# A change to a kernel

A Trainium2 kernel in Tile for eight cores. Each change is traced through the code before it is run; then its result is given, and at the end why.

## The inputs

From the reference program:

~~~python
D_MODEL = 1024
BATCH = 1
SEQ = 1024
DEPTH = 1
D_CONV = D_MODEL
CONV_WIDTH = 3
N_HEADS = 16
HEAD_DIM = 64
D_ATTN = N_HEADS * HEAD_DIM
ATTN_PATTERNS = ((128, 1), (512, 4), (2048, 16))
QB = 128
IN_COLS = 4 * D_CONV + 4 * D_ATTN + 2 * D_MODEL
EPS = 1e-6
kernel_name = "hybrid_gated_shortconv_dilated_alibi_attn"
_drawn_inputs = setup_float32
def setup_float32(seed: int = 0) -> dict:
    key = jax.random.key(0)
    ks = jax.random.split(key, 10)
    f32 = jnp.float32
    x = jax.random.normal(ks[0], (BATCH, SEQ, D_MODEL), f32)
    norm_g = 1.0 + 0.02 * jax.random.normal(ks[1], (DEPTH, D_MODEL), f32)
    w_in = jax.random.normal(ks[2], (DEPTH, D_MODEL, IN_COLS), f32) * D_MODEL ** -0.5
    b_merge = 0.01 * jax.random.normal(ks[3], (DEPTH, 2 * D_MODEL), f32)
    conv_w = jax.random.normal(ks[4], (DEPTH, CONV_WIDTH, D_CONV), f32) * CONV_WIDTH ** -0.5
    w_out_conv = jax.random.normal(ks[5], (DEPTH, D_CONV, D_MODEL), f32) * D_CONV ** -0.5
    w_out_attn = jax.random.normal(ks[6], (DEPTH, D_ATTN, D_MODEL), f32) * D_ATTN ** -0.5
    w_o = jax.random.normal(ks[7], (DEPTH, D_MODEL, D_MODEL), f32) * D_MODEL ** -0.5
    final_g = 1.0 + 0.02 * jax.random.normal(ks[8], (D_MODEL,), f32)
    return {"x": x, "norm_g": norm_g, "w_in": w_in, "b_merge": b_merge,
            "conv_w": conv_w, "w_out_conv": w_out_conv, "w_out_attn": w_out_attn,
            "w_o": w_o, "final_g": final_g}
def setup_float32(seed=0):
    import zlib
    import numpy as np
    out = dict(_drawn_inputs(seed))
    spreads = {}
    factors = {'norm_g': 3.994, 'b_merge': 29.547, 'final_g': 8.952}
    for name, (base, spread) in spreads.items():
        noise = np.random.default_rng([zlib.crc32(name.encode()), seed]).standard_normal(out[name].shape)
        drawn = base * np.exp(spread * noise) if base else spread * noise
        out[name] = __import__('jax').numpy.asarray(drawn.astype(out[name].dtype))
    for name, factor in factors.items():
        out[name] = (out[name] * factor).astype(out[name].dtype)
    return out
def setup_inputs():
    return {k: jnp.asarray(v).astype(jnp.bfloat16) for k, v in setup_float32(0).items()}
~~~

## The kernel

This version passes the check below. Lines that stand in the diff are not repeated here, as marked.

~~~python
import numpy as np
import concourse.bass as bass
from concourse import mybir
from concourse.libnrt import PhysicalAddress
from concourse.replica_groups import get_dma_mask_from_physical
AF = mybir.ActivationFunctionType
ALU = mybir.AluOpType
BF = mybir.dt.bfloat16
F32 = mybir.dt.float32
G8 = [list(range(8))]
EPS = 1e-6
NEG = -1.0e30
# ... lines 13 to 18 stand in the diff
    q = np.arange(128)[:, None]
    j = np.arange(1024)[None, :]
    delta = q + 896 - j
    c = np.zeros(delta.shape, np.int64)
    for window, d in ((128, 1), (512, 4), (2048, 16)):
        c += (delta >= 0) & (delta % d == 0) & (delta <= window)
    logc = np.where(c > 0, np.log(np.maximum(c, 1).astype(np.float64)), NEG).astype(np.float32)
    slopes = np.exp2(-8.0 * np.arange(1, 17) / 16).astype(np.float32)
    sl = np.zeros((128, 16), np.float32)
    sl[:, :] = -slopes[None, :]
    pair = (np.arange(128)[:, None] % 64 == np.arange(128)[None, :] % 64).astype(np.float32)
    return logc, sl, np.eye(128, dtype=np.float32), pair
def kernel(tc, ins, outs):
    nc = tc.nc
    logc_np, sl_np, eye_np, pair_np = _tables()
    logc_d = nc.inline_tensor(logc_np)
    sl_d = nc.inline_tensor(sl_np)
    eye_d = nc.inline_tensor(eye_np)
    pair_d = nc.inline_tensor(pair_np)
    x, w_in = ins["x"][0], ins["w_in"][0]
    out = outs[0][0]
    with (
        tc.sbuf_pool(name="const", bufs=1) as cp,
        tc.sbuf_pool(name="work", bufs=2) as wp,
        tc.psum_pool(name="pp", bufs=2) as pp,
        tc.psum_pool(name="ps", bufs=1) as ps,
    ):
        uh = [cp.tile([128, 8, b - a, 128], BF, name=f"uh{i}") for i, (a, b) in enumerate(PIECES)]
        rb = [cp.tile([128, 8, 64], BF, name=f"rb{i}") for i in range(2)]
        ra = [cp.tile([128, 8, 64], BF, name=f"ra{i}") for i in range(2)]
        rg = [cp.tile([128, 8, 2, 64], BF, name=f"rg{i}") for i in range(2)]
        oa = cp.tile([128, 8, 512], BF, name="oa")
        od = nc.dram_tensor("o_all", [512, 1024], BF)[:, :]
        xd = nc.dram_tensor("x_all", [1024, 1024], BF)[:, :]
        with tc.collective(
            replica_groups=G8,
            shared_outs=[t[:] for t in (*uh, *rb, *ra, *rg, oa)] + [xd, od],
            sems=18,
        ) as cc:
            with tc.manual_schedule():
                _body(tc, nc, cc, cp, wp, pp, ps, ins, x, w_in, out, eye_d, pair_d, sl_d, logc_d, uh, rb, ra, rg, oa, xd, od)
def _body(tc, nc, cc, cp, wp, pp, ps, ins, x, w_in, out, eye_d, pair_d, sl_d, logc_d, uh, rb, ra, rg, oa, xd, od):
    xo = cp.tile([128, 1024], BF, name="xo")
    nc.sync.dma_start(out=xo[:, 0:512], in_=x[:, 0:512])
    nc.scalar.dma_start(out=xo[:, 512:1024], in_=x[:, 512:1024])
    eye = cp.tile([128, 128], F32, name="eye")
    nc.scalar.dma_start(out=eye[:], in_=eye_d[:, :])
    mhalf = cp.tile([128, 1], F32, name="mhalf")
    nc.vector.memset(mhalf[:], -0.5)
    epst = cp.tile([128, 1], F32, name="epst")
    nc.vector.memset(epst[:], EPS)
    tiny = cp.tile([128, 1], F32, name="tiny")
    nc.scalar.activation(tiny[:], mhalf[:], AF.Sqrt, scale=-1.0)
    grow = cp.tile([8, 128], BF, name="grow")
    nc.scalar.dma_start(out=grow[:], in_=ins["norm_g"][0].rearrange("(k p) -> k p", k=8))
    warm = cp.tile([128, 512], BF, name="warm")
    nc.gpsimd.memset(warm[:], 0.0)
    pid = nc.sync.partition_id()
    wvz = cp.tile([128, 8, 256], BF, name="wvz")
    wst = {g: cp.tile([128, 8, 128], BF, name=f"w{g}")[:] for g in (0, 1, 2, 3, 4, 5, 8, 9)}
    wst[6] = wvz[:, :, 0:128]
    wst[7] = wvz[:, :, 128:256]
    def load_w(g):
        return nc.sync.dma_start(
            out=wst[g],
            in_=w_in[:, bass.ds(pid * 128 + g * 1024, 128)].rearrange("(k p) c -> p k c", p=128),
        )
    load_w(4)
    load_w(5)
    idn = cp.tile([128, 128], BF, name="idn")
    nc.vector.tensor_copy(idn[:], eye[:])
    xr = cp.tile([128, 1024], BF, name="xr")
    pair = cp.tile([128, 128], F32, name="pair")
    wps = pp.tile([128, 512], F32, name="mm")
    def warm_up(n):
        for _ in range(n):
            nc.tensor.matmul(wps[:], warm[:, 0:128], warm[:], start=True, stop=True)
    ss = cp.tile([128, 2], F32, name="ss")
    rs = cp.tile([128, 1], F32, name="rs")
    junk = wp.tile([128, 1024], BF, name="junk", tag="p0")
    warm_up(4)
    nc.scalar.activation(junk[:, 0:512], xo[:, 0:512], AF.Square, scale=1.0 / 32, accum_out=ss[:, 0:1])
    nc.vector.tensor_tensor_reduce(
        junk[:, 512:1024], xo[:, 512:1024], xo[:, 512:1024], 1.0 / 1024, 0.0, ALU.mult, ALU.add, ss[:, 1:2]
    )
    nc.vector.tensor_scalar(ss[:, 1:2], ss[:, 1:2], EPS, None, ALU.add)
    nc.scalar.activation(rs[:], ss[:, 0:1], AF.Sqrt, bias=ss[:, 1:2])
    nc.vector.reciprocal(rs[:], rs[:])
    gps = ps.tile([128, 8], BF, name="o")
    nc.tensor.transpose(gps[:], grow[:], idn[0:8, 0:8])
    gf = cp.tile([128, 8], F32, name="gf")
    nc.scalar.copy(gf[:], gps[:])
    warm_up(2)
    xs = cp.tile([128, 1024], BF, name="xs")
    tps, uss = [], []
    for j, (k0, k1) in enumerate(PIECES):
        cs = slice(k0 * 128, k1 * 128)
        nc.vector.tensor_scalar(xs[:, cs], xo[:, cs], rs[:], None, ALU.mult)
    for j, (k0, k1) in enumerate(PIECES):
        tp = ps.tile([128, k1 - k0, 128], BF, name=("pt", "s0", "s1", "o", "pt")[j])
        us = cp.tile([128, k1 - k0, 128], BF, name=f"us{j}")
        for k in range(k0, k1):
            nc.tensor.transpose(tp[:, k - k0, :], xs[:, k * 128 : (k + 1) * 128], idn[:])
        warm_up(1 if j < 4 else 3)
        for k in range(k0, k1):
            if j in (2, 4):
                nc.vector.tensor_scalar(us[:, k - k0, :], tp[:, k - k0, :], gf[:, k : k + 1], None, ALU.mult)
            else:
                nc.scalar.activation(us[:, k - k0, :], tp[:, k - k0, :], AF.Copy, scale=gf[:, k : k + 1])
        sem = cc.sems[j] if j < 4 else cc.sems[16]
        inc = cc.remote_dma_broadcast_einops(uh[j][:], us[:], remote_sem=sem, repeat="R p k s -> S p R k s")
        cc.wait_inc(sem, inc, acquire=[uh[j][:]])
        if j == 2:
            nc.gpsimd.memset(wvz[:, 0:1, 0:2], 0.0)
            load_w(6)
        if j == 4:
            nc.gpsimd.memset(wvz[:, 0:1, 128:130], 0.0)
            load_w(7)
    nsl = cp.tile([128, 2], F32, name="nsl")
    nc.sync.dma_start(out=nsl[:], in_=sl_d[:, bass.ds(pid * 2, 2)])
    logc = cp.tile([128, 1024], F32, name="logc")
    nc.sync.dma_start(out=logc[:], in_=logc_d[:, :])
    load_w(2)
    load_w(0)
    cw = cp.tile([128, 3], BF, name="cw")
    nc.sync.dma_start(out=cw[:], in_=ins["conv_w"][0].rearrange("t p -> p t"))
    load_w(3)
    load_w(1)
    bm = cp.tile([128, 2], BF, name="bm")
    for t in range(2):
        nc.sync.dma_start(
            out=bm[:, t : t + 1],
            in_=ins["b_merge"][0][bass.ds(pid * 128 + t * 1024, 128)].rearrange("(p o) -> p o", o=1),
        )
    load_w(8)
    load_w(9)
    wo = []
    for n in ("w_out_attn", "w_out_conv", "w_o"):
        t = cp.tile([128, 8, 1024], BF, name=n)
        nc.sync.dma_start(out=t[:], in_=ins[n][0].rearrange("(k p) e -> p k e", p=128))
        wo.append(t)
    woa, woc, wof = wo
    fg = cp.tile([128, 512], BF, name="fg", tag="g")
    for e in range(2):
        nc.sync.dma_start(
            out=fg[e * 64 : (e + 1) * 64, :],
            in_=ins["final_g"][e * 512 : (e + 1) * 512].unsqueeze(0).broadcast_to((64, 512)),
        )
    nc.sync.dma_start(out=pair[:], in_=pair_d[:, :])
    delta = wp.tile([128, 1024], F32, name="lg0")
    nc.gpsimd.iota(delta[:], [[-1, 1024]], base=896, channel_multiplier=1, allow_small_or_imprecise_dtypes=True)
# ... lines 170 to 175 stand in the diff
    pk = ps.tile([128, 1024], F32, name="s1")
    for k0, k1 in PIECES:
# ... lines 178 to 333 stand in the diff
            ogT[:, hf * 4 : hf * 4 + 4, :].rearrange("p a b -> p (a b)"),
            remote_sem=cc.sems[4 + hf],
# ... lines 336 to 475 stand in the diff
        return next(i for i, (r0, r1) in enumerate(GROUPS) if r0 <= r < r1)
    def chip_core(pa, rank):
        cores = (PhysicalAddress.from_phys(pa.phys - pa.phys % 8 + i, pa.node_id) for i in range(8))
        return next(c for c in cores if c.to_logical() % 8 == rank)
    def mask_of(src, dst):
        return 0xFFFF if src.phys == dst.phys else get_dma_mask_from_physical(src.phys, dst.phys)
    for arm in tc.SwitchCoreId([mybir.EngineType.Pool], n=128):
        me = arm.logical % 8
        dst = chip_core(arm.pa, 0)
        cc.remote_dma(
            land(me),
            yo1[:],
            remote_sem=cc.sems[11 + group_of(me)],
            pid=dst.pnc,
            routing_id=dst.rid,
            dma_engine_mask=mask_of(arm.pa, dst),
        )
        if me == 0:
            for i, (r0, r1) in enumerate(GROUPS):
                n = sum(mask_of(chip_core(arm.pa, r), dst).bit_count() for r in range(r0, r1))
                cc.wait_inc(cc.sems[11 + i], n, acquire=[od[r0 * 64 : r1 * 64, :]])
    with tc.If(pid == 0):
        for e in range(2):
            nc.sync.dma_start(
                out=out[0:512, e * 512 : (e + 1) * 512].rearrange("(r p) c -> p r c", p=64),
                in_=oa[e * 64 : (e + 1) * 64, :, :],
            )
        for r0, r1 in GROUPS:
            nc.sync.dma_start(out=out[512 + r0 * 64 : 512 + r1 * 64, :], in_=od[r0 * 64 : r1 * 64, :])
~~~

## The check

Each version is built for the chip and then run in the instruction-level simulator with its race detector on. The run must end, and the outputs must be finite and agree with the reference within bounds. A version can fail by a data race, a semaphore race, a deadlock, NaN or inf, wrong values, a read of memory that it has not written, or a refusal by the build. The simulator fills memory that was never written with NaN and refuses most reads of bytes that still belong to an earlier tile. Tile gives a tile its slot at its first write; tiles of one tag take their slots in the order in which the code first writes them, while other ready work may be reordered; a deadlock over slots is found when the kernel is built. The race detector takes semaphore waits and drains, with what follows from them, as order. Queue order serves between TensorE's matmuls and transposes, except in the row-tile case below; on another engine it does not order a compute instruction's write after an earlier compute instruction's read, whatever the distance. It also counts as data races, when nothing orders them, two engines on one PSUM bank and 32-partition quadrant, reads included; two matmuls from different row tiles of one tiling mode into one bank and quadrant; and two Pool instructions in which different Q7 cores both read or both write the same 16 partitions, the cores being counted from each operand's start partition. A wait on an engine's compute instruction covers its earlier compute instructions. Most reads of SBUF or PSUM bytes last written under another tensor's name are refused, padding included.

## Change 1, to the kernel above

~~~diff
--- before.py
+++ after.py
@@ -13,6 +13,56 @@
 GROUPS = ((0, 2), (2, 4), (4, 6), (6, 7), (7, 8))
 PIECES = ((0, 1), (1, 2), (2, 4), (4, 6), (6, 8))
 ALL = ("core_a", "core_b", "hbm")
+ORDER = (3, 2, 1, 0, 7, 6, 5, 4)
+ARRIVE = {6: 14.4, 7: 16.0, 2: 19.0, 0: 20.5, 3: 22.1, 1: 23.6, 8: 25.2, 9: 26.6}
+LAT = 0.13
+class Op:
+    pass
+class Sched:
+    def __init__(self, slots):
+        self.ops, self.free = [], {r: [0.0] * n for r, n in slots.items()}
+    def op(self, eng, dur, fn, deps=(), at=0.0, prio=0.0, acq=(), rel=()):
+        o = Op()
+        o.eng, o.dur, o.fn, o.at, o.prio, o.acq, o.rel = eng, dur, fn, at, prio, acq, list(rel)
+        o.deps = [d for d in deps if d is not None]
+        o.n, o.end = len(self.ops), None
+        self.ops.append(o)
+        return o
+    def hold(self, slot, o):
+        self.free[slot].pop()
+        o.rel.append(slot)
+    def emit(self, clock):
+        todo = list(self.ops)
+        while todo:
+            best = None
+            for eng, now in clock.items():
+                ready = []
+                for o in todo:
+                    if o.eng != eng or any(d.end is None for d in o.deps) or any(not self.free[r] for r in o.acq):
+                        continue
+                    t = max([o.at] + [d.end + (LAT if d.eng != eng else 0.0) for d in o.deps])
+                    t = max([t] + [min(self.free[r]) + LAT for r in o.acq])
+                    ready.append((t, o))
+                if not ready:
+                    continue
+                first = min(t for t, _ in ready)
+                start = max(first, now if eng != "NET" else 0.0)
+                _, _, t, o = min((o.prio, o.n, t, o) for t, o in ready if t <= start + 1e-9)
+                start = max(t, start)
+                if best is None or (start, o.n) < best[:2]:
+                    best = (start, o.n, o)
+            start, _, o = best
+            for r in o.acq:
+                self.free[r].remove(min(self.free[r]))
+            o.end = start + o.dur
+            if o.eng != "NET":
+                clock[o.eng] = o.end
+            for r in o.rel:
+                self.free[r].append(o.end)
+            todo.remove(o)
+            if o.fn is not None:
+                o.fn()
+        return clock
 def input_shard_spec():
     return {"conv_w": (None, None, ALL), "x": (None, ALL, None)}
 def _tables():
@@ -170,6 +220,10 @@
     def ut(k, r0, r1):
         j = next(j for j, (a, b) in enumerate(PIECES) if a <= k < b)
         return uh[j][:, r0:r1, k - PIECES[j][0], :]
+    sc = Sched({"s0": 1, "s1": 1, "pt": 1, "o": 1, "mm": 2})
+    op = sc.op
+    def psum(tag, shape, dt=F32):
+        return (pp if tag == "mm" else ps).tile(shape, dt, name=tag)
     qT = cp.tile([128, 1024], BF, name="qT")
     kT = cp.tile([128, 1024], BF, name="kT")
     pq = ps.tile([128, 1024], F32, name="s0")
@@ -178,156 +232,280 @@
         for p, g in ((pq, 4), (pk, 5)):
             for hf in range(2):
                 for k in range(k0, k1):
-                    last_qk = nc.tensor.matmul(
+                    nc.tensor.matmul(
                         p[:, hf * 512 : (hf + 1) * 512],
                         wst[g][:, k, :],
                         ut(k, hf * 4, hf * 4 + 4),
                         start=k == 0,
                         stop=k == 7,
                     )
-    for hf in range(2):
+    def qk_evict(hf):
         hc = slice(hf * 512, (hf + 1) * 512)
-        nc.vector.tensor_copy(kT[:, hc], pk[:, hc])
-        nc.scalar.activation(qT[:, hc], pq[:, hc], AF.Copy, scale=0.125)
+        return (
+            op("DVE", 0.6, lambda: nc.vector.tensor_copy(kT[:, hc], pk[:, hc]), at=15.9),
+            op("ACT", 0.48, lambda: nc.scalar.activation(qT[:, hc], pq[:, hc], AF.Copy, scale=0.125), at=15.0),
+        )
+    ev0, ev1 = qk_evict(0), qk_evict(1)
+    sc.hold("s0", ev1[1])
+    sc.hold("s1", ev1[0])
     vb = cp.tile([128, 8, 128], BF, name="vb")
     sz = cp.tile([128, 8, 128], BF, name="sz")
-    def seq_unit(w, i0, evict):
+    expset = op("ACT", 1.3, None, deps=[ev0[1], ev1[1]])
+    def seq_unit(w, i0, at, prio):
         box = []
-        def half(j0):
-            if j0 == 0:
-                box.append(pp.tile([128, 4, 128], F32, name="mm"))
-            for j in range(j0, j0 + 2):
-                for k in range(8):
-                    nc.tensor.matmul(
-                        box[0][:, j, :],
-                        ut(k, i0 + j, i0 + j + 1).rearrange("p r s -> p (r s)"),
-                        w[:, k, :],
-                        start=k == 0,
-                        stop=k == 7,
-                    )
-            if j0 == 2:
-                evict(box[0], i0)
-        return [lambda: half(0), lambda: half(2)]
-    def v_evict(p, i0):
-        nc.vector.tensor_copy(vb[:, i0 : i0 + 4, :], p[:])
-    def za_evict(p, i0):
-        th = wp.tile([128, 4, 128], BF, name="th", tag="th3")
-        nc.scalar.activation(th[:], p[:], AF.Tanh, scale=0.5)
-        nc.vector.scalar_tensor_tensor(sz[:, i0 : i0 + 4, :], th[:], 1.0, p[:], ALU.add, ALU.mult)
-    def unit(g, hf, evict):
+        def part(j):
+            if j == 0:
+                box.append(psum("mm", [128, 4, 128]))
+            for k in range(8):
+                nc.tensor.matmul(
+                    box[0][:, j, :],
+                    ut(k, i0 + j, i0 + j + 1).rearrange("p r s -> p (r s)"),
+                    w[:, k, :],
+                    start=k == 0,
+                    stop=k == 7,
+                )
+        last = None
+        for j in range(4):
+            last = op("PE", 0.5, lambda j=j: part(j), deps=[last], at=at, prio=prio, acq=["mm"] if j == 0 else [])
+        return last, box
+    def unit(g, hf, prio):
         box = []
-        def half(k0):
+        def part(k0):
             if k0 == 0:
-                box.append(pp.tile([128, 512], F32, name="mm"))
-            for k in range(k0, k0 + 4):
+                box.append(psum("mm", [128, 512]))
+            for k in range(k0, k0 + 2):
                 nc.tensor.matmul(
                     box[0][:], wst[g][:, k, :], ut(k, hf * 4, hf * 4 + 4), start=k == 0, stop=k == 7
                 )
-            if k0 == 4:
-                evict(box[0])
-        return [lambda: half(0), lambda: half(4)]
+        last = None
+        for k0 in range(0, 8, 2):
+            last = op(
+                "PE", 0.5, lambda k0=k0: part(k0), deps=[last], at=ARRIVE[g], prio=prio, acq=["mm"] if k0 == 0 else []
+            )
+        return last, box
+    v_done = {}
+    sz_done = {}
+    def v_unit(i0):
+        pe, box = seq_unit(wst[6], i0, ARRIVE[6], 1)
+        v_done[i0] = op("DVE", 0.6, lambda: nc.vector.tensor_copy(vb[:, i0 : i0 + 4, :], box[0][:]), deps=[pe], rel=["mm"], prio=1)
+    def za_unit(i0, prio):
+        pe, box = seq_unit(wst[7], i0, ARRIVE[7], prio)
+        th = []
+        def tanh():
+            th.append(wp.tile([128, 4, 128], BF, name="th", tag="th3"))
+            nc.scalar.activation(th[0][:], box[0][:], AF.Tanh, scale=0.5)
+        t = op("ACT", 0.48, tanh, deps=[pe, expset], prio=prio)
+        sz_done[i0] = op(
+            "DVE",
+            0.6,
+            lambda: nc.vector.scalar_tensor_tensor(sz[:, i0 : i0 + 4, :], th[0][:], 1.0, box[0][:], ALU.add, ALU.mult),
+            deps=[t],
+            rel=["mm"],
+            prio=prio,
+        )
+    v_unit(0)
+    v_unit(4)
+    za_unit(0, 3)
+    za_unit(4, 30)
+    bias = [None, None]
+    def make_bias(h):
+        bias[h] = cp.tile([128, 1024], F32, name=f"bias{h}")
+        nc.vector.scalar_tensor_tensor(bias[h][:], delta[:], nsl[:, h : h + 1], logc[:], ALU.mult, ALU.add)
+    b_done = [op("DVE", 1.2, lambda h=h: make_bias(h), at=17.5, prio=2) for h in range(2)]
     u = cp.tile([128, 1026], BF, name="u")
     nc.gpsimd.memset(u[:, 0:2], 0.0)
     cwf = cp.tile([128, 3], F32, name="cwf")
+    cw_done = op("DVE", 0.07, lambda: nc.vector.tensor_copy(cwf[:], cw[:]), at=21.0, prio=29)
     bmh = cp.tile([128, 2], F32, name="bmh")
-    def conv_units(hf):
+    bm_done = op("DVE", 0.07, lambda: nc.vector.tensor_scalar(bmh[:], bm[:], 0.5, None, ALU.mult), at=25.0, prio=29)
+    recv = {}
+    u_done = []
+    def conv(hf, prio):
         b0 = hf * 512
-        box = {}
-        def e_cg(p):
-            box["cgs"] = wp.tile([128, 512], BF, name="cgs")
-            nc.scalar.copy(box["cgs"][:], p[:])
-        def e_xc(p):
-            nc.vector.tensor_tensor(u[:, 2 + b0 : 514 + b0], p[:], box["cgs"][:], ALU.mult)
-            box["cv"] = wp.tile([128, 512], F32, name="cv")
-            nc.gpsimd.tensor_scalar(box["cv"][:], u[:, b0 : b0 + 512], cwf[:, 0:1], None, ALU.mult)
-        def e_zc(p):
-            cv = box["cv"]
-            th2 = wp.tile([128, 512], F32, name="th2")
-            nc.scalar.activation(th2[:], p[:], AF.Tanh, scale=0.5)
-            for t in (1, 2):
-                nc.vector.scalar_tensor_tensor(
-                    cv[:], u[:, b0 + t : b0 + t + 512], cwf[:, t : t + 1], cv[:], ALU.mult, ALU.add
-                )
-            box["szc"] = wp.tile([128, 512], F32, name="szc")
-            nc.vector.scalar_tensor_tensor(box["szc"][:], th2[:], 1.0, p[:], ALU.add, ALU.mult)
-        def e_bg(p):
-            cv = box["cv"]
-            nc.vector.scalar_tensor_tensor(cv[:], box["szc"][:], 0.5, cv[:], ALU.mult, ALU.mult)
-            sa = cp.tile([128, 512], BF, name=f"sa{hf}")
-            nc.vector.tensor_tensor(sa[:], p[:], cv[:], ALU.mult)
+        cgs, cv, th2, szc = [], [], [], []
+        def e_cg():
+            cgs.append(wp.tile([128, 512], BF, name="cgs"))
+            nc.scalar.copy(cgs[0][:], bcg[0][:])
+        def e_xc():
+            nc.vector.tensor_tensor(u[:, 2 + b0 : 514 + b0], bxc[0][:], cgs[0][:], ALU.mult)
+        def tap0():
+            cv.append(wp.tile([128, 512], F32, name="cv"))
+            nc.gpsimd.tensor_scalar(cv[0][:], u[:, b0 : b0 + 512], cwf[:, 0:1], None, ALU.mult)
+        def tap(t):
+            nc.vector.scalar_tensor_tensor(
+                cv[0][:], u[:, b0 + t : b0 + t + 512], cwf[:, t : t + 1], cv[0][:], ALU.mult, ALU.add
+            )
+        def e_th():
+            th2.append(wp.tile([128, 512], F32, name="th2"))
+            nc.scalar.activation(th2[0][:], bzc[0][:], AF.Tanh, scale=0.5)
+        def e_zc():
+            szc.append(wp.tile([128, 512], F32, name="szc"))
+            nc.vector.scalar_tensor_tensor(szc[0][:], th2[0][:], 1.0, bzc[0][:], ALU.add, ALU.mult)
+        def e_cv():
+            nc.vector.scalar_tensor_tensor(cv[0][:], szc[0][:], 0.5, cv[0][:], ALU.mult, ALU.mult)
+        sa = cp.tile([128, 512], BF, name=f"sa{hf}")
+        def e_bg():
+            nc.vector.tensor_tensor(sa[:], bbg[0][:], cv[0][:], ALU.mult)
+        def send():
             inc = cc.remote_dma_broadcast_einops(
                 ra[hf][:], sa[:], remote_sem=cc.sems[6 + hf], rearrange="R p (S s) -> S p R s"
             )
             cc.wait_inc(cc.sems[6 + hf], inc, acquire=[ra[hf][:]])
-        return unit(2, hf, e_cg) + unit(0, hf, e_xc) + unit(3, hf, e_zc) + unit(1, hf, e_bg)
-    def gate_units(hf):
+        pcg, bcg = unit(2, hf, prio)
+        o1 = op("ACT", 0.48, e_cg, deps=[pcg, expset], rel=["mm"], prio=prio)
+        pxc, bxc = unit(0, hf, prio)
+        o2 = op("DVE", 0.6, e_xc, deps=[pxc, o1, *u_done], rel=["mm"], prio=prio)
+        u_done.append(o2)
+        o3 = op("POOL", 0.7, tap0, deps=[o2, cw_done], prio=prio)
+        o4 = op("DVE", 0.66, lambda: tap(1), deps=[o3], prio=prio + 1)
+        o5 = op("DVE", 0.66, lambda: tap(2), deps=[o4], prio=prio + 1)
+        pzc, bzc = unit(3, hf, prio)
+        o6 = op("ACT", 0.48, e_th, deps=[pzc, expset], prio=prio)
+        o7 = op("DVE", 0.6, e_zc, deps=[o6], rel=["mm"], prio=prio)
+        o8 = op("DVE", 0.6, e_cv, deps=[o7, o5], prio=prio)
+        pbg, bbg = unit(1, hf, prio)
+        o9 = op("DVE", 0.6, e_bg, deps=[pbg, o8], rel=["mm"], prio=prio)
+        o10 = op("POOL", 0.2, send, deps=[o9], prio=prio)
+        recv["a", hf] = op("NET", 3.0, None, deps=[o10])
+    tanhs = []
+    def gates(hf, prio):
         sg = cp.tile([128, 8, 2, 64], BF, name=f"sg{hf}")
-        def evict(t, p):
-            th3 = wp.tile([128, 512], BF, name="th3")
-            nc.scalar.activation(th3[:], p[:], AF.Tanh, bias=bmh[:, t : t + 1], scale=0.5)
-            nc.vector.tensor_scalar(
-                sg[:, :, t, :], th3[:].rearrange("p (a b) -> p a b", a=8), 0.5, 0.5, ALU.mult, ALU.add
-            )
-            if t == 0:
-                inc = cc.remote_dma_broadcast_einops(
-                    rg[hf][:].rearrange("p r t s -> p r (t s)"),
-                    sg[:].rearrange("p r t s -> p r (t s)"),
-                    remote_sem=cc.sems[8 + hf],
-                    rearrange="R p S s -> S p R s",
+        done = []
+        for t in (1, 0):
+            pe, box = unit(8 + t, hf, prio)
+            th3 = []
+            def tanh(t=t, th3=th3, box=box):
+                th3.append(wp.tile([128, 512], BF, name="th3"))
+                nc.scalar.activation(th3[0][:], box[0][:], AF.Tanh, bias=bmh[:, t : t + 1], scale=0.5)
+            def fin(t=t, th3=th3):
+                nc.vector.tensor_scalar(
+                    sg[:, :, t, :], th3[0][:].rearrange("p (a b) -> p a b", a=8), 0.5, 0.5, ALU.mult, ALU.add
                 )
-                cc.wait_inc(cc.sems[8 + hf], inc, acquire=[rg[hf][:]])
-        return unit(9, hf, lambda p: evict(1, p)) + unit(8, hf, lambda p: evict(0, p))
+            o1 = op("ACT", 0.48, tanh, deps=[pe, expset, bm_done], rel=["mm"], prio=prio)
+            tanhs.append(o1)
+            done.append(op("DVE", 0.3, fin, deps=[o1], prio=prio))
+        def send():
+            inc = cc.remote_dma_broadcast_einops(
+                rg[hf][:].rearrange("p r t s -> p r (t s)"),
+                sg[:].rearrange("p r t s -> p r (t s)"),
+                remote_sem=cc.sems[8 + hf],
+                rearrange="R p S s -> S p R s",
+            )
+            cc.wait_inc(cc.sems[8 + hf], inc, acquire=[rg[hf][:]])
+        recv["g", hf] = op("NET", 3.0, None, deps=[op("POOL", 0.2, send, deps=done, prio=prio)])
     ogT = cp.tile([128, 8, 128], BF, name="ogT")
-    st = {}
-    def qk(qb):
+    ogs = {0: [], 1: []}
+    def attend(qb, prio):
         n = (qb + 1) * 128
-        for c0 in range(0, n, 512):
-            for h in range(2):
-                hs = slice(h * 64, (h + 1) * 64)
-                if c0 == 0:
-                    st["s", h] = ps.tile([128, 1024], F32, name=f"s{h}")
-                c1 = min(c0 + 512, n)
-                nc.tensor.matmul(
-                    st["s", h][:, c0:c1], qT[hs, qb * 128 : n], kT[hs, c0:c1], start=True, stop=True
+        i0 = qb // 4 * 4
+        s, p, pts = [None, None], [None, None], [None, None]
+        st = {}
+        def qk():
+            for c0 in range(0, n, 512):
+                for h in range(2):
+                    hs = slice(h * 64, (h + 1) * 64)
+                    if c0 == 0:
+                        s[h] = psum(f"s{h}", [128, 1024])
+                    c1 = min(c0 + 512, n)
+                    nc.tensor.matmul(s[h][:, c0:c1], qT[hs, qb * 128 : n], kT[hs, c0:c1], start=True, stop=True)
+        def mx(h):
+            st["lg", h] = wp.tile([128, 1024], F32, name=f"lg{h}")
+            st["m", h] = wp.tile([128, 1], F32, name=f"m{h}")
+            nc.vector.tensor_tensor_reduce(
+                st["lg", h][:, :n],
+                s[h][:, :n],
+                bias[h][:, 896 - qb * 128 : 1024],
+                -1.0,
+                3.0e38,
+                ALU.add,
+                ALU.min,
+                st["m", h][:],
+            )
+        def ex(h):
+            p[h] = wp.tile([128, 1024], BF, name=f"p{h}")
+            st["den", h] = wp.tile([128, 1], F32, name=f"den{h}")
+            nc.scalar.activation(
+                p[h][:, :n], st["lg", h][:, :n], AF.Exp, bias=st["m", h][:], scale=-1.0, accum_out=st["den", h][:]
+            )
+        def rd(h):
+            st["rden", h] = wp.tile([128, 1], F32, name=f"rden{h}")
+            nc.vector.reciprocal(st["rden", h][:], st["den", h][:])
+        def tr(h):
+            st["pt", h] = psum("pt", [128, 1024], BF)
+            for kb in range(qb + 1):
+                ks = slice(kb * 128, (kb + 1) * 128)
+                nc.tensor.transpose(st["pt", h][:, ks], p[h][:, ks], idn[:])
+        def cpy(h):
+            pts[h] = wp.tile([128, 1024], BF, name=f"pts{h}")
+            (nc.vector.tensor_copy, nc.scalar.copy)[h](pts[h][:, :n], st["pt", h][:, :n])
+        def pv(h):
+            if h == 0:
+                st["o"] = psum("o", [128, 128])
+            hs = slice(h * 64, (h + 1) * 64)
+            for kb in range(qb + 1):
+                ks = slice(kb * 128, (kb + 1) * 128)
+                nc.tensor.matmul(st["o"][:, hs], pts[h][:, ks], vb[:, kb, hs], start=kb == 0, stop=kb == qb)
+        def scale(h):
+            if h == 0:
+                st["og"] = wp.tile([128, 128], BF, name="og")
+            hs = slice(h * 64, (h + 1) * 64)
+            nc.vector.scalar_tensor_tensor(
+                st["og"][:, hs], st["o"][:, hs], st["rden", h][:], sz[:, qb, hs], ALU.mult, ALU.mult
+            )
+        def out_t():
+            st["ot"] = psum("o", [128, 128], BF)
+            nc.tensor.transpose(st["ot"][:], st["og"][:], idn[:])
+        def out_c():
+            nc.scalar.activation(ogT[:, qb, :], st["ot"][:], AF.Copy, scale=0.5)
+        k = n / 1024
+        o_qk = op("PE", 0.1 + 0.5 * k, qk, deps=[*ev0, *ev1], prio=prio, acq=["s0", "s1"])
+        o_ex, o_rd, o_pv = [], [], []
+        o_mx = [
+            op("DVE", 0.07 + 1.07 * k, lambda h=h: mx(h), deps=[o_qk, b_done[h]], prio=prio, rel=[f"s{h}"])
+            for h in range(2)
+        ]
+        o_cp = []
+        for h in range(2):
+            o_ex.append(op("ACT", 0.28 + 0.85 * k, lambda h=h: ex(h), deps=[o_mx[h], expset], prio=prio))
+            o_rd.append(op("DVE", 0.08, lambda h=h: rd(h), deps=[o_ex[h]], prio=prio))
+            o_tr = op("PE", 0.1 + 0.55 * k, lambda h=h: tr(h), deps=[o_ex[h]], prio=prio, acq=["pt"])
+            o_cp.append(
+                op(
+                    ("DVE", "ACT")[h],
+                    (0.07 + 0.53 * k, 0.06 + 0.85 * k)[h],
+                    lambda h=h: cpy(h),
+                    deps=[o_tr],
+                    prio=prio,
+                    rel=["pt"],
                 )
-    def soft(qb, h):
-        n = (qb + 1) * 128
-        lg = wp.tile([128, 1024], F32, name=f"lg{h}")
-        m = wp.tile([128, 1], F32, name=f"m{h}")
-        nc.vector.tensor_tensor_reduce(
-            lg[:, :n], st["s", h][:, :n], bias[h][:, 896 - qb * 128 : 1024], -1.0, 3.0e38, ALU.add, ALU.min, m[:]
-        )
-        p = wp.tile([128, 1024], BF, name=f"p{h}")
-        den = wp.tile([128, 1], F32, name=f"den{h}")
-        nc.scalar.activation(p[:, :n], lg[:, :n], AF.Exp, bias=m[:], scale=-1.0, accum_out=den[:])
-        st["p", qb, h], st["den", qb, h] = p, den
-    def tr(qb, h):
-        n = (qb + 1) * 128
-        p = st["p", qb, h]
-        pt = ps.tile([128, 1024], BF, name="pt")
-        for kb in range(qb + 1):
-            ks = slice(kb * 128, (kb + 1) * 128)
-            nc.tensor.transpose(pt[:, ks], p[:, ks], idn[:])
-        pts = wp.tile([128, 1024], BF, name=f"pts{h}")
-        (nc.vector.tensor_copy, nc.scalar.copy)[h](pts[:, :n], pt[:, :n])
-        st["pts", h] = pts
-    def pv(qb, h):
-        if h == 0:
-            st["o"] = ps.tile([128, 128], F32, name="o")
-            st["og"] = wp.tile([128, 128], BF, name="og")
-        hs = slice(h * 64, (h + 1) * 64)
-        for kb in range(qb + 1):
-            ks = slice(kb * 128, (kb + 1) * 128)
-            nc.tensor.matmul(st["o"][:, hs], st["pts", h][:, ks], vb[:, kb, hs], start=kb == 0, stop=kb == qb)
-    def og_scale(qb, h):
-        hs = slice(h * 64, (h + 1) * 64)
-        rden = wp.tile([128, 1], F32, name=f"rden{h}")
-        nc.vector.reciprocal(rden[:], st["den", qb, h][:])
-        nc.vector.scalar_tensor_tensor(st["og"][:, hs], st["o"][:, hs], rden[:], sz[:, qb, hs], ALU.mult, ALU.mult)
-    def og_out(qb):
-        ot = ps.tile([128, 128], BF, name="o")
-        nc.tensor.transpose(ot[:], st["og"][:], idn[:])
-        nc.scalar.activation(ogT[:, qb, :], ot[:], AF.Copy, scale=0.5)
+            )
+        for h in range(2):
+            o_pv.append(
+                op(
+                    "PE",
+                    0.05 + 0.35 * k,
+                    lambda h=h: pv(h),
+                    deps=[o_cp[h], v_done[0], v_done[i0], *o_pv],
+                    prio=prio,
+                    acq=["o"] if h == 0 else [],
+                )
+            )
+        o_sc = []
+        for h in range(2):
+            o_sc.append(
+                op(
+                    "DVE",
+                    0.2,
+                    lambda h=h: scale(h),
+                    deps=[o_rd[h], o_pv[1], sz_done[i0], *o_sc],
+                    prio=prio,
+                    rel=["o"] if h == 1 else [],
+                )
+            )
+        o_t = op("PE", 0.1, out_t, deps=o_sc, prio=prio - 0.5, acq=["o"])
+        ogs[qb // 4].append(op("ACT", 0.16, out_c, deps=[o_t], prio=prio - 0.5, rel=["o"]))
+    for i, qb in enumerate(ORDER):
+        attend(qb, 4 + i)
     def send_attn(hf):
         inc = cc.remote_dma_broadcast_einops(
             rb[hf][:],
@@ -336,140 +514,131 @@
             rearrange="R p (S s) -> S p R s",
         )
         cc.wait_inc(cc.sems[4 + hf], inc, acquire=[rb[hf][:]])
-    def tail_tile(shape, tag):
-        return pp.tile(shape, F32, name="mm") if tag is None else ps.tile(shape, F32, name=tag)
+    for hf in range(2):
+        o1 = op("POOL", 0.2, lambda hf=hf: send_attn(hf), deps=ogs[hf], prio=0)
+        recv["b", hf] = op("NET", 3.0, None, deps=[o1])
+        if hf == 0:
+            sent_a = o1
+    def send_x():
+        inc = cc.remote_dma_broadcast_einops(xd, xo[:], remote_sem=cc.sems[17], repeat="R p f -> S (R p) f")
+        cc.wait_inc(cc.sems[17], inc, acquire=[xd])
+        for h in range(2):
+            nc.sync.dma_start(out=xr[h * 64 : (h + 1) * 64, :], in_=xd[bass.ds(pid * 64 + h * 512, 64), :])
+    recv["x"] = op("NET", 9.0, None, deps=[op("POOL", 0.2, send_x, deps=[sent_a], prio=0, at=45.0)])
+    conv(0, 40)
+    gates(0, 45)
+    conv(1, 50)
+    gates(1, 55)
     mgs, gas = {}, {}
-    def y_units(hf, tags):
-        def piece(w, src, t, c, tag):
-            y = tail_tile([128, 4, 64], tag)
-            for m_ in range(c, c + 4):
+    def y_piece(hf, w, src, t, c, tag, deps, at, prio):
+        box = []
+        def part(m0):
+            if m0 == c:
+                box.append(psum(tag, [128, 4, 64]))
+            for m_ in range(m0, m0 + 2):
                 for k in range(8):
                     nc.tensor.matmul(
-                        y[:, m_ - c, :], w[:, k, m_ * 128 : (m_ + 1) * 128], src[:, k, :], start=k == 0, stop=k == 7
+                        box[0][:, m_ - c, :],
+                        w[:, k, m_ * 128 : (m_ + 1) * 128],
+                        src[:, k, :],
+                        start=k == 0,
+                        stop=k == 7,
                     )
+        def gate():
             g = cp.tile([128, 4, 64], F32, name=f"g{t}{c}")
-            nc.vector.tensor_tensor(g[:], y[:], rg[hf][:, c : c + 4, t, :], ALU.mult)
+            nc.vector.tensor_tensor(g[:], box[0][:], rg[hf][:, c : c + 4, t, :], ALU.mult)
             if t == 1:
-                gas[c] = g
+                gas[hf, c] = g
             else:
-                mgs[c] = cp.tile([128, 4, 64], BF, name=f"mg{c}")
-                nc.vector.tensor_tensor(mgs[c][:], gas[c][:], g[:], ALU.add)
-        return [
-            lambda: piece(woa, rb[hf], 1, 0, tags[0]),
-            lambda: piece(woa, rb[hf], 1, 4, tags[1]),
-            lambda: piece(woc, ra[hf], 0, 0, tags[2]),
-            lambda: piece(woc, ra[hf], 0, 4, tags[3]),
-        ]
-    def z_rows(hf, tz):
+                gas[hf, c, 0] = g
+        def merge():
+            mgs[hf, c] = cp.tile([128, 4, 64], BF, name=f"mg{c}")
+            nc.vector.tensor_tensor(mgs[hf, c][:], gas[hf, c][:], gas[hf, c, 0][:], ALU.add)
+        o1 = op("PE", 0.55, lambda: part(c), deps=deps, at=at, prio=prio, acq=[tag])
+        o2 = op("PE", 0.55, lambda: part(c + 2), deps=[o1], prio=prio)
+        o3 = op("DVE", 0.34, gate, deps=[o2, recv["g", hf]], prio=prio, rel=[tag])
+        return op("DVE", 0.34, merge, deps=[o3], prio=prio) if t == 0 else o3
+    def y_rows(hf, tags, prio, before):
+        a0 = y_piece(hf, woa, rb[hf], 1, 0, tags[0], [recv["b", hf], *before], 32.9, prio)
+        a1 = y_piece(hf, woa, rb[hf], 1, 4, tags[1], [recv["b", hf], a0], 32.9, prio)
+        c0 = y_piece(hf, woc, ra[hf], 0, 0, tags[2], [recv["a", hf], a0], 39.2, prio)
+        c1 = y_piece(hf, woc, ra[hf], 0, 4, tags[3], [recv["a", hf], a1], 39.2, prio)
+        return c0, c1
+    def z_rows(hf, tz, tp, mdone, prio):
         fs = cp.tile([128, 2], F32, name="fs")
         zg = cp.tile([128, 512], F32, name="zg")
-        pf = ps.tile([128, 1], F32, name="s0" if hf else "o")
+        sq, zs = [], []
         for c, (c0, c1) in enumerate(((0, 384), (384, 512))):
-            z = tail_tile([128, c1 - c0], tz[c])
-            for e in range(2):
-                nc.tensor.matmul(
-                    z[e * 64 : (e + 1) * 64, :],
-                    idn[:, hf * 64 : (hf + 1) * 64],
-                    xr[:, e * 512 + c0 : e * 512 + c1],
-                    start=True,
-                    stop=False,
-                )
-            for k in range(8):
-                for e in range(2):
-                    nc.tensor.matmul(
-                        z[e * 64 : (e + 1) * 64, :],
-                        mgs[k // 4 * 4][:, k % 4, :],
-                        wof[:, k, e * 512 + c0 : e * 512 + c1],
-                        start=False,
-                        stop=k == 7,
-                    )
-            junk2 = wp.tile([128, c1 - c0], BF, name="junk2", tag="th3")
-            nc.scalar.activation(junk2[:], z[:], AF.Square, scale=1.0 / 32, accum_out=fs[:, c : c + 1])
-            nc.vector.tensor_tensor(zg[:, c0:c1], z[:], fg[:, c0:c1], ALU.mult)
-            nc.tensor.matmul(pf[:], pair[:], fs[:, c : c + 1], start=c == 0, stop=c == 1)
+            box = []
+            def part(h, c=c, c0=c0, c1=c1, box=box):
+                if h == 0:
+                    box.append(psum(tz[c], [128, c1 - c0]))
+                    for e in range(2):
+                        nc.tensor.matmul(
+                            box[0][e * 64 : (e + 1) * 64, :],
+                            idn[:, hf * 64 : (hf + 1) * 64],
+                            xr[:, e * 512 + c0 : e * 512 + c1],
+                            start=True,
+                            stop=False,
+                        )
+                for k in range(h * 4, h * 4 + 4):
+                    for e in range(2):
+                        nc.tensor.matmul(
+                            box[0][e * 64 : (e + 1) * 64, :],
+                            mgs[hf, k // 4 * 4][:, k % 4, :],
+                            wof[:, k, e * 512 + c0 : e * 512 + c1],
+                            start=False,
+                            stop=k == 7,
+                        )
+            def square(c=c, c0=c0, c1=c1, box=box):
+                junk2 = wp.tile([128, c1 - c0], BF, name="junk2", tag="th3")
+                nc.scalar.activation(junk2[:], box[0][:], AF.Square, scale=1.0 / 32, accum_out=fs[:, c : c + 1])
+            def weigh(c=c, c0=c0, c1=c1, box=box):
+                nc.vector.tensor_tensor(zg[:, c0:c1], box[0][:], fg[:, c0:c1], ALU.mult)
+            d = 0.1 + (c1 - c0) / 384 * 0.9
+            o1 = op("PE", d, lambda f=part: f(0), deps=[mdone[0], recv["x"], *zs], at=45.5, prio=prio + c, acq=[tz[c]])
+            o2 = op("PE", d, lambda f=part: f(1), deps=[o1, mdone[1]], prio=prio + c)
+            zs = [o2]
+            sq.append(op("ACT", 0.2 + (c1 - c0) / 1000, square, deps=[o2], prio=prio))
+            zw = op("DVE", 0.1 + (c1 - c0) / 1000, weigh, deps=[o2, sq[-1]], prio=prio, rel=[tz[c]])
+        pf = []
+        def pairs():
+            pf.append(psum(tp, [128, 1]))
+            for c in range(2):
+                nc.tensor.matmul(pf[0][:], pair[:], fs[:, c : c + 1], start=c == 0, stop=c == 1)
         fr = cp.tile([128, 1], F32, name="fr")
-        if hf == 0:
-            fe = cp.tile([128, 1], F32, name="fe")
-            nc.vector.tensor_scalar(fe[:], pf[:], EPS, None, ALU.add)
-            nc.gpsimd.tensor_tensor(fr[:], fe[:], mhalf[:], ALU.pow)
-        else:
-            nc.scalar.activation(fr[:], pf[:], AF.Sqrt, bias=epst[:])
-            nc.vector.reciprocal(fr[:], fr[:])
         yo = cp.tile([128, 512], BF, name=f"yo{hf}")
-        nc.vector.tensor_scalar(yo[:, 0:320], zg[:, 0:320], fr[:], None, ALU.mult)
-        nc.scalar.activation(yo[:, 320:512], zg[:, 320:512], AF.Copy, scale=fr[:])
-        return yo
-    fills = []
-    def fill(n):
-        for _ in range(min(n, len(fills))):
-            fills.pop(0)()
-    def run(*us):
-        for f in us:
-            f()
-    v0 = seq_unit(wst[6], 0, v_evict)
-    v1 = seq_unit(wst[6], 4, v_evict)
-    za0 = seq_unit(wst[7], 0, za_evict)
-    za1 = seq_unit(wst[7], 4, za_evict)
-    run(*v0)
-    bias = []
-    def make_bias(h):
-        b = cp.tile([128, 1024], F32, name=f"bias{h}")
-        nc.vector.scalar_tensor_tensor(b[:], delta[:], nsl[:, h : h + 1], logc[:], ALU.mult, ALU.add)
-        bias.append(b)
-    run(*v1)
-    make_bias(0)
-    make_bias(1)
-    nc.vector.tensor_copy(cwf[:], cw[:])
-    order = [3, 2, 1, 0, 7, 6, 5, 4]
-    qk(order[0])
-    soft(order[0], 0)
-    soft(order[0], 1)
-    run(*za0)
-    fills += za1 + conv_units(0) + gate_units(0) + conv_units(1)
-    steps = {3: (1, 1, 1, 0), 2: (1, 1, 1, 0), 1: (1, 1, 0, 0), 0: (1, 1, 0, 0)}
-    for i, qb in enumerate(order):
-        nxt = order[i + 1] if i < 7 else None
-        n1, n2, n3, n4 = steps.get(qb, (1, 1, 1, 1))
-        if qb == 2:
-            nc.vector.tensor_scalar(bmh[:], bm[:], 0.5, None, ALU.mult)
-        fill(n1)
-        if nxt is not None:
-            qk(nxt)
-        tr(qb, 0)
-        if nxt is not None:
-            soft(nxt, 0)
-        fill(n2)
-        tr(qb, 1)
-        pv(qb, 0)
-        if nxt is not None:
-            soft(nxt, 1)
-        og_scale(qb, 0)
-        fill(n3)
-        pv(qb, 1)
-        og_scale(qb, 1)
-        fill(n4)
-        og_out(qb)
-        if qb == 0:
-            send_attn(0)
-            inc = cc.remote_dma_broadcast_einops(
-                xd, xo[:], remote_sem=cc.sems[17], repeat="R p f -> S (R p) f"
-            )
-            cc.wait_inc(cc.sems[17], inc, acquire=[xd])
-            for h in range(2):
-                nc.sync.dma_start(out=xr[h * 64 : (h + 1) * 64, :], in_=xd[bass.ds(pid * 64 + h * 512, 64), :])
-        if qb == 5:
-            fills += y_units(0, (None, None, None, None))
-    send_attn(1)
-    fill(len(fills))
-    gb = gate_units(1)
-    run(*gb[:2])
-    yo0 = z_rows(0, (None, None))
-    inc = cc.remote_dma_broadcast_einops(oa[:], yo0[:], remote_sem=cc.sems[10], repeat="R p f -> S p R f")
-    cc.wait_inc(cc.sems[10], inc, acquire=[oa[:]])
-    run(*gb[2:])
-    nc.scalar.activation(tiny[:], mhalf[:], AF.Sqrt, scale=-1.0)
-    run(*y_units(1, ("s0", "s1", "pt", "o")))
-    yo1 = z_rows(1, (None, None))
+        def root():
+            if hf == 0:
+                fe = cp.tile([128, 1], F32, name="fe")
+                nc.vector.tensor_scalar(fe[:], pf[0][:], EPS, None, ALU.add)
+                nc.gpsimd.tensor_tensor(fr[:], fe[:], mhalf[:], ALU.pow)
+            else:
+                nc.scalar.activation(fr[:], pf[0][:], AF.Sqrt, bias=epst[:])
+                nc.vector.reciprocal(fr[:], fr[:])
+        o_p = op("PE", 0.6, pairs, deps=sq, prio=prio, acq=[tp])
+        o_r = op("DVE", 0.1, root, deps=[o_p], prio=prio, rel=[tp])
+        o_n = op("NET", 0.8, None, deps=[o_r])
+        oy1 = op(
+            "DVE", 0.25, lambda: nc.vector.tensor_scalar(yo[:, 0:320], zg[:, 0:320], fr[:], None, ALU.mult), deps=[o_n, zw], prio=prio
+        )
+        oy2 = op(
+            "ACT", 0.25, lambda: nc.scalar.activation(yo[:, 320:512], zg[:, 320:512], AF.Copy, scale=fr[:]), deps=[o_n, zw], prio=prio
+        )
+        return yo, [oy1, oy2]
+    m0 = y_rows(0, ["mm"] * 4, 60, [])
+    yo0, y0_done = z_rows(0, ["mm"] * 2, "o", m0, 70)
+    def send_a():
+        inc = cc.remote_dma_broadcast_einops(oa[:], yo0[:], remote_sem=cc.sems[10], repeat="R p f -> S p R f")
+        cc.wait_inc(cc.sems[10], inc, acquire=[oa[:]])
+    a_sent = op("POOL", 0.2, send_a, deps=y0_done, prio=70)
+    sq_set = op(
+        "ACT", 1.3, lambda: nc.scalar.activation(tiny[:], mhalf[:], AF.Sqrt, scale=-1.0), deps=[*tanhs, *ogs[1]], prio=59
+    )
+    m1 = y_rows(1, ["s0", "s1", "pt", "o"], 65, [])
+    yo1, y1_done = z_rows(1, ["mm"] * 2, "s0", m1, 80)
+    op("POOL", 0.0, None, deps=[*y1_done, a_sent, sq_set])
+    sc.emit({"PE": 15.9, "DVE": 15.0, "ACT": 15.0, "POOL": 15.0, "NET": 0.0})
     def land(r):
         return od[r * 64 : r * 64 + 64, :].rearrange("p (e c) -> e p c", e=2)
     def group_of(r):
~~~

### Trace

1. The diff by hunk.
 - Hunk 1 adds `ORDER`, `ARRIVE` and `Sched`, a build-time list scheduler.
 - Hunk 2 makes the table of slot counts s0, s1, pt, o: 1, mm: 2.
 - Hunk 3 turns projections, conv, gates and attention into `op` closures over tags mm, s0, s1, pt, o, lg, m, p, den, rden, pts, og, cgs, cv, th2, szc, th3.
 - Hunk 4 does the same for the sends on sems 4, 5, 10 and 17, y and z rows.

2. What `emit` guarantees. An op is emitted only when each `d.end` is set and each `acq` slot is in `free`. `free` grows only when an op with that `rel` is emitted. So every PSUM tile's last accessor precedes, in code order, the tile of its tag that takes its slot, provided `rel` sits on the last accessor.
 - s0: `mx(0)` releases and is the only reader. pt: `cpy`. o: `scale(1)`, with `scale(0)` ordered by `*o_sc`. mm in za: `sz_done`, after tanh. mm in z: `weigh`, which depends on `square`.
 - The held s0 and s1 are released by ev1. ev0 has the same `at` and a lower `n`, so it goes first.
 - `wps` is last used before `emit`.
 - Banks: s0 2, s1 2, pt 1, o 1, mm 2 = 8. It fits.

3. Can the slot model stall and leave `best` None? First parts of mm units depend on nothing but `at`. Conv is 40/50, gates 45/55, y(0) 60. An early conv(1) cg unit (at 19.0) may pass conv(0) xc (20.5), but `e_cg` frees its slot without xc. `e_xc(1)` needs `e_xc(0)`; both units become ready at 20.5 and prio 40 is taken first. y(0) tiles need `recv["g",0]`, and the prio 45 units take slots before prio 60. y(1) needs `recv["b",1]`, so all attention has released s0, s1, pt and o. No stall appears.

4. Missing data edges? A read emitted before its write would be a read of unwritten memory.
 - vb: `deps=[o_cp[h], v_done[0], v_done[i0], ...]`; for qb=7, blocks 0 to 7 are covered. sz: `sz_done[i0]`. bias: `b_done[h]`.
 - u: hf 1 reads columns 512 onward, of which 512 and 513 come from hf 0; `*u_done` orders them.
 - cwf: tap0 has `cw_done`, and the later taps follow it. bmh: `bm_done`.
 - ogT: `deps=ogs[hf]`, filled by the eight `attend` calls before that line runs.
 - xr: `recv["x"]` follows `send_x`. mgs: `mdone[0]` before k 0..3, `mdone[1]` before k 4..7. fs: `deps=sq`. zg: `zw` is the c=1 weigh; the c=0 weigh stands earlier on DVE.
 - Closures bind `c`, `h`, `t`, `box` by default arguments. All closed.

5. PSUM groups cut into parts. z has two groups, on partitions 0-63 and 64-127 of one bank. The Trainium skill's PSUM page says `first_mm` clears the bank only on the written quadrants, so the halves do not disturb each other. In "o", pv(1) starts after pv(0) has ended, so cleared bits cost nothing; scale(0) now waits for `o_pv[1]`, keeping VectorE off that bank while TensorE writes. y groups run one after another.

6. Work tags with two slots, outside the model. lg0 holds delta, then qb 3, then qb 2. The third needs both `make_bias`; qk(2) needs s1 from `mx(1)` of qb 3, which needs `b_done[1]`. p0: junk, qb 3, qb 2; junk ended early. m, den, p, pts: a third generation needs the attention two blocks back to lag; ex and tr of the older block have lower prio and are ready sooner. rden at qb 5 needs scale(7), hence `sz_done[4]`, prio 30 but ready from 16.0 with mm free before conv. cgs, cv, th2 and szc have only two users. th3: a third tanh comes about two units (4 us) after the first; its `fin` would have to starve on DVE that long. Attention leaves DVE gaps, so this is unlikely, not impossible.

7. Tags with one slot: do hf 1's `g` tiles come before hf 0's `merge`? Both are on DVE, so that order would hang. Let T be the end of the last gates(1) unit on PE. Gate(1) waits for `recv["g",1]`: tanh to T+0.61, fin T+1.04, send T+1.37, NET T+4.50, ready T+4.63. y(0) takes PE at T: a0 to 1.1, its gate to 1.57, and, since a1 and c0 wait for that gate and c1 for a1's, a1 2.8, c0 3.9, c1 5.0. merge(0,0) ends about 4.7, the c1 gate runs 5.13 to 5.47, and merge(0,4) is ready at 5.47 with prio 60. If y(1)'s a0 piece ran early, its gate is ready at 4.63, but DVE is then in merge(0,0); y(1)'s a1 waits for that gate, so its own gate comes after merge(0,4). The margin is a few tenths of a us, and a contended mm slot could spoil it. It holds on this estimate.

8. `mg0`: y(1) has prio 65 and z(0) 70, so merge(1,0) is emitted before the last z(0) matmul that reads the old `mg0`. The new tile's first write thus precedes the old tile's last read in the code. Does it close a cycle? DVE stops at merge(1,0) until PE ends the first part of z(0) c=1. PE before that runs y(1) pieces on slots freed by attention, and z(0) on the two mm slots, freed by hf 0's gates, which stand earlier on DVE. xr comes by DMA; mgs[0,4] was merged before. Nothing on that path needs DVE after merge(1,0). It is a delay, not a cycle, if the builder keeps order per engine; whether `manual_schedule` demands slots in total code order is not shown.

9. fs, zg, fr across halves. With E the end of z(0) on PE, pairs(0) starts near E+0.6 and oy1(0) near E+2.4. z(1) c=0 needs 2.0 plus the 0.6 of pairs, so square(1) is at E+2.7 and weigh(1) after E+3.3. Old readers come first. fr(1) is written much later.

10. Semaphores. Each of 4 to 10 and 17 still has one send and one `wait_inc`, all on Pool in one order on all cores, since `emit` has no core-dependent input. `send_x` has the same source and destination. Operand kinds are those of the removed code; the Pool compute ops that the change moves, tap0 and the pow, read SBUF.

11. Weighing. No data edge, bank or semaphore is found broken. The riskiest access is merge(1,c) reusing `mg{c}` ahead of z(0)'s reads, closed by z(0) taking only mm slots that hf 0's gates already freed. Next is the thin margin on `g{t}{c}`. If it fails, the likely form is a slot deadlock at build. The forecast is a pass.

Verdict before the run: it passes the check (chance of passing: 64 in 100).

### Result

The version deadlocked.

~~~text
concourse.bass_interp.DeadlockException: Deadlock detected!
Tile rden0_604 (needed by I-605, InstReciprocal from kernel.py::432) is waiting for a slot of tag 'rden0' (without tag= or offset=, a tile's tag is its name) of pool 'work' (bufs=2); all of that tag's slots are held by rden0_529, rden0_564.
If the tiles on a line above must be live at the same time, raise bufs= for their tag or give some of them another tag.
Core 0, ins I-611, InstCustomDveAnt from kernel.py::414 deadlocked waiting for instruction I-605, InstReciprocal from kernel.py::432 to start in instruction I-611
Core 0, ins I-620, InstTensorScalarPtr from kernel.py::452 deadlocked waiting for instruction I-611, InstCustomDveAnt from kernel.py::414 to start in instruction I-620
Core 0, ins I-623, InstActivation from kernel.py::427 deadlocked waiting for instruction I-611, InstCustomDveAnt from kernel.py::414 to complete in instruction I-623
Core 0, ins I-626, InstTensorScalarPtr from kernel.py::452 deadlocked waiting for instruction I-620, InstTensorScalarPtr from kernel.py::452 to start in instruction I-626
Core 0, ins I-628, InstTensorCopy from kernel.py::440 deadlocked waiting for instruction I-626, InstTensorScalarPtr from kernel.py::452 to start in instruction I-628
Core 0, ins I-630, InstReciprocal from kernel.py::432 deadlocked waiting for instruction I-628, InstTensorCopy from kernel.py::440 to start in instruction I-630
Core 0, ins I-632, InstMatmult from kernel.py::457 deadlocked waiting for instruction I-626, InstTensorScalarPtr from kernel.py::452 to complete in instruction I-632
Core 0, ins I-632, InstMatmult from kernel.py::457 deadlocked waiting for instruction I-620, InstTensorScalarPtr from kernel.py::452 to complete in instruction I-632
Core 0, ins I-635, InstCustomDveAnt from kernel.py::414 deadlocked waiting for instruction I-630, InstReciprocal from kernel.py::432 to start in instruction I-635
Core 0, ins I-637, InstMatmult from kernel.py::437 deadlocke
~~~

## Why change 1 failed

Another version passed the same check. Against the failing version (the hunks that bear on the fault; one other is left out):

~~~diff
--- before.py
+++ after.py
@@ -16,6 +16,8 @@
 ORDER = (3, 2, 1, 0, 7, 6, 5, 4)
 ARRIVE = {6: 14.4, 7: 16.0, 2: 19.0, 0: 20.5, 3: 22.1, 1: 23.6, 8: 25.2, 9: 26.6}
 LAT = 0.13
+DBG = 0
+TWO = ("mm", "lg0", "lg1", "p0", "p1", "pts0", "pts1", "th3")
 class Op:
     pass
 class Sched:
@@ -220,7 +223,7 @@
     def ut(k, r0, r1):
         j = next(j for j, (a, b) in enumerate(PIECES) if a <= k < b)
         return uh[j][:, r0:r1, k - PIECES[j][0], :]
-    sc = Sched({"s0": 1, "s1": 1, "pt": 1, "o": 1, "mm": 2})
+    sc = Sched({t: 2 if t in TWO else 1 for t in ("s0", "s1", "pt", "o", *TWO)})
     op = sc.op
     def psum(tag, shape, dt=F32):
         return (pp if tag == "mm" else ps).tile(shape, dt, name=tag)
@@ -294,13 +297,13 @@
         def tanh():
             th.append(wp.tile([128, 4, 128], BF, name="th", tag="th3"))
             nc.scalar.activation(th[0][:], box[0][:], AF.Tanh, scale=0.5)
-        t = op("ACT", 0.48, tanh, deps=[pe, expset], prio=prio)
+        t = op("ACT", 0.48, tanh, deps=[pe, expset], prio=prio, acq=["th3"])
         sz_done[i0] = op(
             "DVE",
             0.6,
             lambda: nc.vector.scalar_tensor_tensor(sz[:, i0 : i0 + 4, :], th[0][:], 1.0, box[0][:], ALU.add, ALU.mult),
             deps=[t],
-            rel=["mm"],
+            rel=["mm", "th3"],
             prio=prio,
         )
     v_unit(0)
@@ -381,9 +384,9 @@
                 nc.vector.tensor_scalar(
                     sg[:, :, t, :], th3[0][:].rearrange("p (a b) -> p a b", a=8), 0.5, 0.5, ALU.mult, ALU.add
                 )
-            o1 = op("ACT", 0.48, tanh, deps=[pe, expset, bm_done], rel=["mm"], prio=prio)
+            o1 = op("ACT", 0.48, tanh, deps=[pe, expset, bm_done], rel=["mm"], acq=["th3"], prio=prio)
             tanhs.append(o1)
-            done.append(op("DVE", 0.3, fin, deps=[o1], prio=prio))
+            done.append(op("DVE", 0.3, fin, deps=[o1], rel=["th3"], prio=prio))
         def send():
             inc = cc.remote_dma_broadcast_einops(
                 rg[hf][:].rearrange("p r t s -> p r (t s)"),
@@ -410,7 +413,7 @@
                     nc.tensor.matmul(s[h][:, c0:c1], qT[hs, qb * 128 : n], kT[hs, c0:c1], start=True, stop=True)
         def mx(h):
             st["lg", h] = wp.tile([128, 1024], F32, name=f"lg{h}")
-            st["m", h] = wp.tile([128, 1], F32, name=f"m{h}")
+            st["m", h] = cp.tile([128, 1], F32, name=f"m{h}_{qb}")
             nc.vector.tensor_tensor_reduce(
                 st["lg", h][:, :n],
                 s[h][:, :n],
@@ -423,12 +426,12 @@
             )
         def ex(h):
             p[h] = wp.tile([128, 1024], BF, name=f"p{h}")
-            st["den", h] = wp.tile([128, 1], F32, name=f"den{h}")
+            st["den", h] = cp.tile([128, 1], F32, name=f"den{h}_{qb}")
             nc.scalar.activation(
                 p[h][:, :n], st["lg", h][:, :n], AF.Exp, bias=st["m", h][:], scale=-1.0, accum_out=st["den", h][:]
             )
         def rd(h):
-            st["rden", h] = wp.tile([128, 1], F32, name=f"rden{h}")
+            st["rden", h] = cp.tile([128, 1], F32, name=f"rden{h}_{qb}")
             nc.vector.reciprocal(st["rden", h][:], st["den", h][:])
         def tr(h):
             st["pt", h] = psum("pt", [128, 1024], BF)
@@ -447,7 +450,7 @@
                 nc.tensor.matmul(st["o"][:, hs], pts[h][:, ks], vb[:, kb, hs], start=kb == 0, stop=kb == qb)
         def scale(h):
             if h == 0:
-                st["og"] = wp.tile([128, 128], BF, name="og")
+                st["og"] = cp.tile([128, 128], BF, name=f"og_{qb}")
             hs = slice(h * 64, (h + 1) * 64)
             nc.vector.scalar_tensor_tensor(
                 st["og"][:, hs], st["o"][:, hs], st["rden", h][:], sz[:, qb, hs], ALU.mult, ALU.mult
@@ -461,14 +464,14 @@
         o_qk = op("PE", 0.1 + 0.5 * k, qk, deps=[*ev0, *ev1], prio=prio, acq=["s0", "s1"])
         o_ex, o_rd, o_pv = [], [], []
         o_mx = [
-            op("DVE", 0.07 + 1.07 * k, lambda h=h: mx(h), deps=[o_qk, b_done[h]], prio=prio, rel=[f"s{h}"])
+            op("DVE", 0.07 + 1.07 * k, lambda h=h: mx(h), deps=[o_qk, b_done[h]], prio=prio, rel=[f"s{h}"], acq=[f"lg{h}"])
             for h in range(2)
         ]
         o_cp = []
         for h in range(2):
-            o_ex.append(op("ACT", 0.28 + 0.85 * k, lambda h=h: ex(h), deps=[o_mx[h], expset], prio=prio))
+            o_ex.append(op("ACT", 0.28 + 0.85 * k, lambda h=h: ex(h), deps=[o_mx[h], expset], prio=prio, acq=[f"p{h}"], rel=[f"lg{h}"]))
             o_rd.append(op("DVE", 0.08, lambda h=h: rd(h), deps=[o_ex[h]], prio=prio))
-            o_tr = op("PE", 0.1 + 0.55 * k, lambda h=h: tr(h), deps=[o_ex[h]], prio=prio, acq=["pt"])
+            o_tr = op("PE", 0.1 + 0.55 * k, lambda h=h: tr(h), deps=[o_ex[h]], prio=prio, acq=["pt"], rel=[f"p{h}"])
             o_cp.append(
                 op(
                     ("DVE", "ACT")[h],
@@ -477,6 +480,7 @@
                     deps=[o_tr],
                     prio=prio,
                     rel=["pt"],
+                    acq=[f"pts{h}"],
                 )
             )
         for h in range(2):
@@ -488,6 +492,7 @@
                     deps=[o_cp[h], v_done[0], v_done[i0], *o_pv],
                     prio=prio,
                     acq=["o"] if h == 0 else [],
+                    rel=[f"pts{h}"],
                 )
             )
         o_sc = []
@@ -591,7 +596,7 @@
                             stop=k == 7,
                         )
             def square(c=c, c0=c0, c1=c1, box=box):
-                junk2 = wp.tile([128, c1 - c0], BF, name="junk2", tag="th3")
+                junk2 = wp.tile([128, c1 - c0], BF, name=f"junk2_{c}")
                 nc.scalar.activation(junk2[:], box[0][:], AF.Square, scale=1.0 / 32, accum_out=fs[:, c : c + 1])
             def weigh(c=c, c0=c0, c1=c1, box=box):
                 nc.vector.tensor_tensor(zg[:, c0:c1], box[0][:], fg[:, c0:c1], ALU.mult)
~~~

The message names the fault: `rden0` has two slots in pool `work` (`bufs=2`), and a third reciprocal needs one while both are held. A slot of `rden0` is freed only by its last reader, `scale(0)`, which reads `st["rden", h][:]`.

Change 1 made the reciprocal its own DVE op with `deps=[o_ex[h]]` and no `acq`. `scale` waits for `o_rd[h], o_pv[1], sz_done[i0]` and, through `o_pv`, for tag "o". `Sched` counts only s0, s1, pt, o and mm. So it may emit `rd(0)` of a third block before `scale(0)` of the oldest pending one. Manual order then puts that `scale` behind the blocked reciprocal on DVE: the slot waits for `scale`, and `scale` waits for the reciprocal. The message shows a 432 reciprocal (I-605) blocked, a 414 instruction (I-611) behind it, then 452 instructions. I-632, the transpose of `out_t` at line 457, waits for both I-620 and I-626, so these are the two `scale` ops of one block. Which of the two holders belongs to that block is not printed, but both slots are still held, so neither holder's `scale(0)` has run.

The old `og_scale` wrote `rden` immediately before its only reader, so one live tile sufficed.

The deciding repair line is `st["rden", h] = cp.tile([128, 1], F32, name=f"rden{h}_{qb}")`: one tile per block, so nothing is reused. That cures this cycle. The same treatment of m, den and og, and `acq`/`rel` for lg, p, pts and th3, remove the same exposure on other tags.

On a chip. The build stops while the instructions are being ordered, so no program exists and nothing reaches a chip.

The trace in hindsight. Step 6 failed. It set out the right danger, "Work tags with two slots, outside the model", then closed "m, den, p, pts" by plausibility: "a third generation needs the attention two blocks back to lag; ex and tr of the older block have lower prio and are ready sooner". For `rden` it discussed only `sz_done[4]` at qb 5. It never simulated `rd` against `scale`, though `deps=[o_ex[h]]` against `o_pv[1], sz_done[i0]` shows that a reciprocal can run ahead, and all durations are printed. Step 6 also left `og`, a two-slot `work` tag that step 1 lists, unexamined, and followed `lg` only as far as qb 2.

Step 2's guarantee covers PSUM tags only, as that step says; step 6 needed it for `work`. Step 3's "No stall appears" asks only whether `emit` runs out of ready ops, and the reported deadlock is not of that kind, so it is not refuted. Step 11's pass falls with step 6. Step 11 also ranked `mg{c}` and `g{t}{c}` first; the message names `rden0` as the tag short of slots, and the repair's printed hunks leave those two reuses alone and that version passed, so neither was the fault. Its remark that a failure would likely be a slot deadlock at build was right. Step 6's remark that th3 is "unlikely, not impossible" was not settled either; the repair gives it slots, but no run shows it failing.

To carry over. When a build-time scheduler reorders ops under manual order, check every rotating tag: either the scheduler models its slots through acquire and release, or the dependencies or the emitted order itself put the last reader of the old tile before the first write of the tile that reuses its slot, or nothing that this last reader waits for stands behind that write.
